# A change to a kernel

A Trainium2 kernel in Tile. Each change is traced through the code before it is run; then its result is given, and at the end why.

## The inputs

From the reference program:

~~~python
D_MODEL = 1024
BATCH = 1
SEQ = 256
DEPTH = 1
N_MIXERS = 2
N_MEM = 256
MEM_HEADS = 4
MEM_HD = 64
SB_HEADS = 12
SB_HD = 64
SB_BLOCK = 128
HG_HEADS = 6
HG_DK = 128
HG_DV = 128
HG_CHUNK = 64
D_FF = 4 * D_MODEL
D_MIX = SB_HEADS * SB_HD + MEM_HEADS * MEM_HD
SB_PROJ = 3 * SB_HEADS * SB_HD + MEM_HEADS * MEM_HD
HG_PROJ = 2 * HG_HEADS * HG_DK + 2 * HG_HEADS * HG_DV + MEM_HEADS * MEM_HD
N_LAYERS_A = (DEPTH + N_MIXERS - 1) // N_MIXERS
N_LAYERS_B = (DEPTH + N_MIXERS - 2) // N_MIXERS
DN_ALPHA = (2 * DEPTH) ** 0.25
DN_BETA = (8 * DEPTH) ** -0.25
LN_EPS = 1e-5
RMS_EPS = 1e-6
DEPTH_2 = 2
N_MLA_LAYERS = (DEPTH_2 + 1) // N_MIXERS
N_HYENA_LAYERS = DEPTH_2 // N_MIXERS
MLA_HEADS = 8
QK_NOPE_DIM = 128
QK_ROPE_DIM = 64
V_HEAD_DIM = 128
Q_LORA_RANK = 384
KV_LORA_RANK = 256
MLA_IN_DIM = Q_LORA_RANK + KV_LORA_RANK + QK_ROPE_DIM
ROPE_THETA = 10000.0
Q_BLOCK = 128
HYENA_ORDER = 2
HYENA_EMB_DIM = 33
HYENA_FILTER_WIDTH = 64
HYENA_FAST_DECAY = 0.3
def setup_inputs(seed=0):
    out = dict(first_inputs(seed))
    for name, value in second_inputs(seed + 1).items():
        if name != "x":
            out[name + "_2"] = value
    return out
def setup_inputs(seed=0):
    import zlib
    import numpy as np
    out = dict(_drawn_inputs(seed))
    spreads = {}
    factors = {'mla_g_q_2': 8.0,
     'mla_g_kv_2': 8.0,
     'hy_freq_2': 4.111,
     'ln1_g_2': 2.675,
     'ln2_g_2': 2.786,
     'ln1_b_2': 6.107,
     'ln2_b_2': 6.551}
    for name, (base, spread) in spreads.items():
        noise = np.random.default_rng([zlib.crc32(name.encode()), seed]).standard_normal(out[name].shape)
        drawn = base * np.exp(spread * noise) if base else spread * noise
        out[name] = __import__('jax').numpy.asarray(drawn.astype(out[name].dtype))
    for name, factor in factors.items():
        out[name] = (out[name] * factor).astype(out[name].dtype)
    return out
~~~

## The kernel

This version passes the check below. Parts that the changes do not touch are left out, as marked.

~~~python
import math
from contextlib import ExitStack
import numpy as np
import concourse.bass as bass
import concourse.tile as tile
from concourse import mybir
from concourse._compat import with_exitstack
F32 = mybir.dt.float32
F32R = mybir.dt.float32r
BF16 = mybir.dt.bfloat16
I32 = mybir.dt.int32
AF = mybir.ActivationFunctionType
ALU = mybir.AluOpType
AX = mybir.AxisListType
PSUM = bass.MemoryType.PSUM
P = 128
S = 256
D = 1024
KT = D // P
LN_EPS = 1e-5
RMS_EPS = 1e-6
ALPHA_1 = 2.0 ** 0.25
ALPHA_2 = 4.0 ** 0.25
SB_PAIRS = 6
FF1_TILES = 32
FF2_TILES = 22
MLA_HEADS = 8
MAGIC = 1.5 * 2.0 ** 23
# ... lines 29 to 31 left out
PI_IN = 3.1415925
RAW_BUFS = 3
SPLIT_BUFS = 5
HY_POOL = 1
WO_POOL = 2
FF2_POOL = (0, 0)
WARM = 12
F4_TAGS = (("f4h0", "f4l0"), ("f4h1", "f4l1"))
@with_exitstack
def block_kernel(ctx, tc, A, out, taps=None):
    nc = tc.nc
    const = ctx.enter_context(tc.tile_pool(name="const", bufs=1))
    xpool = ctx.enter_context(tc.tile_pool(name="xpool", bufs=1))
    wraw = ctx.enter_context(tc.tile_pool(name="wraw", bufs=RAW_BUFS))
    wspl = ctx.enter_context(tc.tile_pool(name="wspl", bufs=SPLIT_BUFS))
    lnp = ctx.enter_context(tc.tile_pool(name="lnp", bufs=1))
    small = ctx.enter_context(tc.tile_pool(name="small", bufs=3))
    accp = ctx.enter_context(tc.tile_pool(name="accp", bufs=1, space=PSUM))
    psp = ctx.enter_context(tc.tile_pool(name="psp", bufs=4, space=PSUM))
    def bank(name="ps"):
        return psp.tile([P, 512], F32, name=name, tag="ps")
    def acc_bank(b, h, name="acc"):
        return accp.tile([P, 512], F32, name=f"{name}{b}{h}", tag=f"acc{b}{h}")
    def acc_banks():
        return [[acc_bank(b, h) for h in range(2)] for b in range(2)]
    def split(hi, lo, src, eng=nc.vector):
        nc.scalar.activation(hi, src, AF.Copy)
        eng.tensor_tensor(lo, src, hi.bitcast(F32), op=ALU.subtract)
    norm = {"inst": None, "after": 0}
    def raw_tile():
        return wraw.tile([P, 1024], F32, name="wraw", tag="wraw")
    share = {"every": 0, "n": 0}
    def weights(ap, dst=None):
        share["n"] += 1
        eng = nc.gpsimd if share["every"] and share["n"] % share["every"] == 0 else nc.vector
        n = ap.shape[-1]
        raw = raw_tile()
        hi, lo = dst or [wspl.tile([P, 1024], F32R, name=t, tag=t) for t in ("whi", "wlo")]
        norm["load"] = nc.sync.dma_start(raw[:, :n], ap)
        with ExitStack() as es:
            if norm["after"] > 0:
                norm["after"] -= 1
                es.enter_context(tc.issue_after(norm["inst"].ins))
            split(hi[:, :n], lo[:, :n], raw[:, :n], eng)
        return hi, lo
    def gemm_b(ps, w, off, x, kts):
        wh, wl = w
        xh, xl = x
        seq = ([(wh, xh, k) for k in range(kts)] + [(wl, xh, k) for k in range(kts)]
               + [(wh, xl, k) for k in range(kts)])
        for i, (a, m, k) in enumerate(seq):
            nc.tensor.matmul(ps, a[:, off + k * P:off + (k + 1) * P], m[:, k, :],
                             start=i == 0, stop=i == len(seq) - 1)
    def mm3(ps, a, m, start, stop):
        (ah, al), (mh, ml) = a, m
        nc.tensor.matmul(ps, ah, mh, start=start, stop=False)
        nc.tensor.matmul(ps, al, mh, start=False, stop=False)
        nc.tensor.matmul(ps, ah, ml, start=False, stop=stop)
    def gemm_a(acc, b, h, act, w, start, stop):
        (ah, al), (wh, wl) = act, w
        tb, nh = slice(b * P, (b + 1) * P), slice(h * 512, (h + 1) * 512)
        mm3(acc[b][h], (ah[:, tb], al[:, tb]), (wh[:, nh], wl[:, nh]), start, stop)
    ident = const.tile([P, P], F32, name="ident")
    ones = const.tile([P, 1], F32, name="ones")
    nc.vector.memset(ones, 1.0)
    mhalf = const.tile([P, 2], F32, name="mhalf")
    nc.vector.memset(mhalf, -0.5)
    halfpi = const.tile([P, 1], F32, name="halfpi")
    nc.vector.memset(halfpi, math.pi / 2)
    def range_reduce(dst, src, n, shift):
        nc.vector.tensor_scalar(n, src, 1.0 / (2 * math.pi), shift, op0=ALU.mult, op1=ALU.add)
        nc.vector.tensor_scalar(n, n, MAGIC, None, op0=ALU.add)
        nc.vector.tensor_scalar(n, n, MAGIC, None, op0=ALU.subtract)
        nc.vector.scalar_tensor_tensor(dst, n, -TWO_PI_1, src, op0=ALU.mult, op1=ALU.add)
        nc.vector.scalar_tensor_tensor(dst, n, -TWO_PI_2, dst, op0=ALU.mult, op1=ALU.add)
        nc.vector.scalar_tensor_tensor(dst, n, -TWO_PI_3, dst, op0=ALU.mult, op1=ALU.add)
        off = 2 * math.pi * shift
        nc.vector.tensor_scalar(dst, dst, PI_IN - off, -PI_IN - off, op0=ALU.min, op1=ALU.max)
    def ln_load(pool, g, b, tags=("ln_g", "ln_b")):
        gb = [pool.tile([P, D], F32, name=t, tag=t) for t in tags]
        for t, ap in zip(gb, (g, b)):
            nc.sync.dma_start(t, bass.AP(tensor=ap.tensor, offset=ap.offset, ap=[[0, P], [1, D]]))
        return gb
    def ln_block(b, acc, x, gb, alpha, last):
# ... lines 116 to 118 left out
        st = small.tile([P, 2, 6], F32, name="ln_st", tag="ln_st")
        for h, sl in enumerate(halves):
            nc.vector.scalar_tensor_tensor(s[:, sl], s[:, sl], alpha, acc[b][h], op0=ALU.mult, op1=ALU.add)
            nc.vector.bn_stats(st[:, h, :], s[:, sl])
        mv = small.tile([P, 2], F32, name="ln_mv", tag="ln_mv")
        nc.vector.bn_aggr(mv, st)
        rs = small.tile([P, 1], F32, name="ln_rs", tag="ln_rs")
        nc.vector.tensor_scalar(rs, mv[:, 1:2], LN_EPS, None, op0=ALU.add)
        nc.gpsimd.tensor_tensor(rs, rs, mhalf[:, :1], op=ALU.pow)
        for sl in halves:
            nc.vector.scalar_tensor_tensor(s[:, sl], s[:, sl], mv[:, 0:1], g[:, sl],
                                           op0=ALU.subtract, op1=ALU.mult)
        for h, sl in enumerate(halves):
            norm["inst"] = nc.vector.scalar_tensor_tensor(s[:, sl], s[:, sl], rs, bb[:, sl],
                                                          op0=ALU.mult, op1=ALU.add)
            if last:
                nc.sync.dma_start(out[b * P:(b + 1) * P, sl], s[:, sl])
                continue
            ps = bank("ln_t")
            for k in range(4):
                kk = 4 * h + k
                nc.tensor.transpose(ps[:, k * P:(k + 1) * P], s[:, kk * P:(kk + 1) * P], ident)
            pv = ps.rearrange("p (k t) -> p k t", k=4)
            kb = (slice(None), slice(4 * h, 4 * h + 4), slice(b * P, (b + 1) * P))
            split(x[0][kb], x[1][kb], pv)
    def new_x():
        return (xpool.tile([P, KT, S], F32R, name="xh", tag="xh"),
                xpool.tile([P, KT, S], F32R, name="xl", tag="xl"))
    def first_mm(b, x, ws, utok):
        ps = bank("f4")
        tb = slice(b * P, (b + 1) * P)
        seq = []
        for k0 in (0, 4):
            for j in (0, 1):
                seq += [(0, j, k) for k in range(k0, k0 + 4)]
        seq += [(1, 0, k) for k in range(KT)]
        for i, (xi, wi, k) in enumerate(seq):
            o = (k % 2) * 512
            nc.tensor.matmul(ps, x[xi][:, k, tb], ws[k // 2][wi][:, o:o + 512],
                             start=i == 0, stop=i == len(seq) - 1)
        nc.scalar.activation(utok[:, b, :], ps, AF.Copy)
    def first_pair(utok, i, ps=None):
        ps = bank("f4t") if ps is None else ps
        for j in range(2):
            for b in range(2):
                c = (2 * i + j) * P
                nc.tensor.transpose(ps[:, j * S + b * P:j * S + (b + 1) * P], utok[:, b, c:c + P], ident)
        return ps[:, :S], ps[:, S:]
    TAIL = 4
    class Down:
        def __init__(self, total, tail=TAIL):
            self.acc, self.n, self.head, self.pend = None, 0, total - tail, []
        def add(self, act, wap):
            w = weights(wap)
            if self.acc is None:
                self.acc = acc_banks()
            if self.n >= self.head:
                self.pend.append((act, w))
            else:
                for b in range(2):
                    for h in range(2):
                        gemm_a(self.acc, b, h, act, w, self.n == 0, False)
            self.n += 1
        def tail(self, b):
            for h in range(2):
                for i, (act, w) in enumerate(self.pend):
                    gemm_a(self.acc, b, h, act, w, False, i == len(self.pend) - 1)
        def end(self, gb, alpha, first, room=None):
            last = first is None
            x = utok = ws = None
            self.tail(0)
            if not last:
                x = new_x()
                utok = lnp.tile([P, 2, 512], F32, name="utok", tag="utok")
            ln_block(0, self.acc, x, gb, alpha, last)
            if not last:
                room = room or [None] * 4
                ws = [weights(first[i], room[i]) for i in range(4)]
            self.tail(1)
            if not last:
                first_mm(0, x, ws, utok)
            with tc.issue_after(norm["inst"].ins):
                ln_block(1, self.acc, x, gb, alpha, last)
            if not last:
                first_mm(1, x, ws, utok)
                norm["after"] = 6
            return x, utok
    def spare(pool, tags):
        room = []
        for pair in tags:
            hi, lo = (pool.tile([P, 2, 1024], F32R, name=t, tag=t) for t in pair)
            room += [(hi[:, i], lo[:, i]) for i in range(2)]
        return room
    def softmax(pool, z, scale, scale_ap):
        z = z.rearrange("p (b s) -> p b s", b=2)
        nm = small.tile([P, 2], F32, name="sm_nm", tag="sm_nm")
        nc.vector.tensor_reduce(nm, z, axis=AX.X, op=ALU.max, negate=True)
        if scale_ap is None:
            nc.vector.tensor_scalar(nm, nm, scale, None, op0=ALU.mult)
        else:
            nc.vector.tensor_tensor(nm, nm, scale_ap, op=ALU.mult)
        p = pool.tile([P, 2, S], F32, name="sm_p", tag="sm_p", bufs=2)
        sm = small.tile([P, 2], F32, name="sm_s", tag="sm_s")
        for b in range(2):
            nc.scalar.activation(p[:, b, :], z[:, b, :], AF.Exp, bias=nm[:, b:b + 1],
                                 scale=scale if scale_ap is None else scale_ap[:, b:b + 1],
                                 accum_out=sm[:, b:b + 1])
        nc.vector.reciprocal(sm, sm)
# ... lines 227 to 229 left out
    def softmax_t(pool, p, tps):
        for m in range(2):
            for b in range(2):
                o = (m * 2 + b) * P
                nc.tensor.transpose(tps[:, o:o + P], p[:, b, m * P:(m + 1) * P], ident)
        pt = pool.tile([P, 2, S], F32, name="sm_pt", tag="sm_pt", bufs=2)
        nc.scalar.activation(pt, tps.rearrange("p (m t) -> p m t", m=2), AF.Copy)
        return pt
    def act_split(pool, ps, tag, bufs):
        hi = pool.tile([P, S], F32R, name=tag + "h", tag=tag + "h", bufs=bufs)
        lo = pool.tile([P, S], F32R, name=tag + "l", tag=tag + "l", bufs=bufs)
        split(hi, lo, ps)
        return hi, lo
    def tap(name):
        if taps and name in taps:
            nc.sync.dma_start(taps[name], xt)
    xt = xpool.tile([P, 2, D], F32, name="xt", tag="xt")
    x = new_x()
    ph = ctx.enter_context(ExitStack())
    p1 = ph.enter_context(tc.tile_pool(name="p1", bufs=1))
    def load_fm(raw, src, dst, k, n):
        rv = raw[:, :n * S].rearrange("p (k t) -> p k t", k=n)
        nc.sync.dma_start(rv, src[:, k:k + n, :])
        split(dst[0][:, k:k + n, :], dst[1][:, k:k + n, :], rv)
    zero = p1.tile([P, 512], BF16, name="zero")
    nc.vector.memset(zero, 0.0)
    ps = bank("warm")
    for _ in range(WARM):
        nc.tensor.matmul(ps, zero[:, :P], zero, start=True, stop=True)
    v_sb = p1.tile([P, 2, 768], F32, name="v_sb")
    vcols = ((0, 512), (512, 768))
    acc = acc_banks()
    pieces = {0: 1, 1: 1, 2: 2, 4: 2, 6: 2}
    for k in range(KT):
        if k in pieces:
            load_fm(p1.tile([P, 2 * S], F32, name="x_raw", tag="x_raw", bufs=2), A["x_fm"], x, k, pieces[k])
        w = weights(A["w_v"][k])
        for b in range(2):
            tb = slice(b * P, (b + 1) * P)
            for h, (n0, n1) in enumerate(vcols):
                mm3(acc[b][h][:, :n1 - n0], (x[0][:, k, tb], x[1][:, k, tb]),
                    (w[0][:, n0:n1], w[1][:, n0:n1]), k == 0, k == KT - 1)
    for b in range(2):
        for h, (n0, n1) in enumerate(vcols):
            nc.vector.tensor_copy(v_sb[:, b, n0:n1], acc[b][h][:, :n1 - n0])
    nc.sync.dma_start(ident, A["c_ident"])
    identb = p1.tile([P, P], BF16, name="identb")
    nc.vector.tensor_copy(identb, ident)
    maskf = p1.tile([P, P + 1], F32, name="maskf")
    nc.sync.dma_start(maskf, A["c_mask"])
    maskb = p1.tile([P, P + 1], BF16, name="maskb")
    nc.vector.tensor_copy(maskb, maskf)
    reset = p1.tile([P, 385], F32, name="reset")
    nc.vector.memset(reset, 0.0)
    nc.vector.memset(reset[:, 128:129], 1.0)
    memx = (p1.tile([P, KT, S], F32R, name="mh"), p1.tile([P, KT, S], F32R, name="ml"))
    vm = p1.tile([P, 2, S], F32, name="vm")
    qk, mix = {}, {}
    def proj(name, wap, src, bufs):
        w = weights(wap)
        ps = bank("proj")
        gemm_b(ps[:, :S], w, 0, src, KT)
        t = p1.tile([P, S], F32, name=name, tag=name[:2], bufs=bufs)
        nc.scalar.activation(t, ps[:, :S], AF.Copy)
        qk[name] = t
    def u_q(i):
        proj(f"q_{i}", A["w_qk"][i], x, 3)
    def u_k(i):
        proj(f"k_{i}", A["w_qk"][6 + i], x, 3)
    def u_qm(i):
        proj(f"mq{i}", A["w_qk"][12 + i], x, 2)
    def u_km(i):
        proj(f"mk{i}", A["w_mk"][i], memx, 2)
    def u_mem():
        for k in (0, 4):
            load_fm(raw_tile(), A["mem_fm"], memx, k, 4)
    def u_vm():
        wv = [weights(A["w_mv"][i]) for i in range(2)]
        for b in range(2):
            ps = bank("vm")
            tb = slice(b * P, (b + 1) * P)
            for k in range(KT):
                w, o = wv[k // 4], (k % 4) * S
                mm3(ps[:, :S], (memx[0][:, k, tb], memx[1][:, k, tb]), (w[0][:, o:o + S], w[1][:, o:o + S]),
                    k == 0, k == KT - 1)
            nc.vector.tensor_copy(vm[:, b, :], ps[:, :S])
    class Stick:
        pv = None
        def __init__(self, head):
            self.h, self.pair, self.hh = head, head // 2, head % 2
        def scores(self):
            r = slice(64 * self.hh, 64 * self.hh + 64)
            q, k = qk[f"q_{self.pair}"], qk[f"k_{self.pair}"]
            z = acc_bank(0, self.hh, "z")
            nc.tensor.matmul(z[:, 0:129], q[r, 0:P], k[r, 0:129], start=True, stop=False)
            nc.tensor.matmul(z[:, 0:129], identb, maskb, start=False, stop=True)
            nc.tensor.matmul(z[:, 129:385], q[r, P:S], k[r, :], start=True, stop=False)
            nc.tensor.matmul(z[:, 257:385], identb, maskb[:, :P], start=False, stop=True)
            w = p1.tile([P, 385], F32, name="sb_w", tag="sb_w", bufs=2)
            stay = p1.tile([P, 385], F32, name="sb_stay", tag="sb_stay", bufs=2)
            nc.scalar.activation(stay, z[:, :385], AF.Sigmoid, scale=-0.125)
            nc.scalar.activation(w, z[:, :385], AF.Sigmoid, scale=0.125)
            later = p1.tile([P, 385], F32, name="sb_later", tag="sb_later", bufs=2)
            nc.vector.tensor_tensor_scan(later[:, 384:0:-1], stay[:, 384:0:-1], reset[:, 384:0:-1], 1.0,
                                         op0=ALU.mult, op1=ALU.max)
            nc.vector.tensor_tensor(w[:, :384], w[:, :384], later[:, 1:385], op=ALU.mult)
            self.w = w
        def turn(self):
            tps = acc_bank(1, 0, "wt")
            for i, o in enumerate((0, 129, 257)):
                nc.tensor.transpose(tps[:, i * P:(i + 1) * P], self.w[:, o:o + P], ident)
            self.wt = p1.tile([P, 384], F32, name="sb_wt", tag="sb_wt", bufs=2)
            nc.scalar.activation(self.wt, tps[:, :384], AF.Copy)
        def values(self):
            if self.hh == 0:
                Stick.pv = acc_bank(1, 1, "pv")
            o = Stick.pv
            c = slice(self.h * 64, self.h * 64 + 64)
            r = slice(64 * self.hh, 64 * self.hh + 64)
            nc.tensor.matmul(o[r, :S], v_sb[:, 0, c], self.wt[:, :S], start=True, stop=False)
            nc.tensor.matmul(o[r, P:S], v_sb[:, 1, c], self.wt[:, S:], start=False, stop=True)
            if self.hh == 1:
                mix[self.pair] = act_split(p1, o[:, :S], f"mix{self.pair}", 1)
    class Mem:
        pv = None
        def __init__(self, head):
            self.h, self.pair, self.hh = head, head // 2, head % 2
        def scores(self):
            r = slice(64 * self.hh, 64 * self.hh + 64)
            q, k = qk[f"mq{self.pair}"], qk[f"mk{self.pair}"]
            z = bank("mz")
            for b in range(2):
                nc.tensor.matmul(z[:, b * S:(b + 1) * S], q[r, b * P:(b + 1) * P], k[r, :],
                                 start=True, stop=True)
            self.p = softmax(p1, z, 0.125, None)
        def turn(self):
            self.pt = softmax_t(p1, self.p, bank("mt"))
        def values(self):
            if self.hh == 0:
                Mem.pv = bank("mo")
            o = Mem.pv
            r = slice(64 * self.hh, 64 * self.hh + 64)
            c = slice(self.h * 64, self.h * 64 + 64)
            for m in range(2):
                nc.tensor.matmul(o[r, :S], vm[:, m, c], self.pt[:, m, :], start=m == 0, stop=m == 1)
            if self.hh == 1:
                mix[6 + self.pair] = act_split(p1, o[:, :S], f"mix{6 + self.pair}", 1)
    def pipeline(heads, filler):
        heads[0].scores()
        for i, hd in enumerate(heads):
            if i + 1 < len(heads):
                heads[i + 1].scores()
            for f, *a in filler.get(i, []):
                f(*a)
            hd.turn()
            if i:
                heads[i - 1].values()
        heads[-1].values()
    dn = Down(8)
    def u_dn(k):
        dn.add(mix[k], A["w_out"][k])
    u_q(0), u_k(0), u_q(1)
    filler = {0: [(u_k, 1)], 8: [(u_k, 5), (u_mem,)], 9: [(u_km, 0)], 10: [(u_qm, 0)], 11: [(u_vm,)],
              12: [(u_km, 1), (u_qm, 1)], 13: [(u_dn, 0)], 14: [(u_dn, 1), (u_dn, 2)], 15: [(u_dn, 3)]}
    for p in range(2, SB_PAIRS):
        filler[2 * p - 3] = [(u_q, p)]
        filler.setdefault(2 * p - 2, []).insert(0, (u_k, p))
    filler[8] = [(u_k, 5), (u_mem,)]
    gb = []
    def u_late():
        with tc.issue_after(norm["load"].ins):
            nc.sync.dma_start(xt, A["x_tm"])
            gb.extend(ln_load(p1, A["ln_mix_g"], A["ln_mix_b"]))
    filler[5].append((u_late,))
    pipeline([Stick(h) for h in range(12)] + [Mem(h) for h in range(4)], filler)
    for k in range(4, 8):
        u_dn(k)
    x, utok = dn.end(gb, ALPHA_1, A["w_up_f"], spare(p1, F4_TAGS))
    ph.close()
    tap("t_mix")
    rs = ctx.enter_context(ExitStack())
    rope = rs.enter_context(tc.tile_pool(name="rope", bufs=1))
    ph = ctx.enter_context(ExitStack())
    p2 = ph.enter_context(tc.tile_pool(name="p2", bufs=1))
    gb = ln_load(p2, A["ln_ffn_g"], A["ln_ffn_b"])
    dn = Down(FF1_TILES)
    def ff1_mm(j):
        w = weights(A["w_up"][j - 4])
        ps = bank("up")
        gemm_b(ps[:, :S], w, 0, x, KT)
        return ps[:, :S]
    def ff1_act(ps):
        h = p2.tile([P, S], F32, name="h", tag="h", bufs=2)
        nc.scalar.activation(h, ps, AF.Relu)
        nc.vector.tensor_tensor(h, h, h, op=ALU.mult)
        return act_split(p2, h, "h", 7)
    cosT = rope.tile([P, S], F32, name="cosT")
    sinT = rope.tile([P, S], F32, name="sinT")
    f_hl = const.tile([P, 2, P], F32R, name="f_hl")
    def rope_tables():
        posi = p2.tile([P, S], I32, name="posi")
        pp = A["positions"]
        nc.sync.dma_start(posi, bass.AP(tensor=pp.tensor, offset=pp.offset, ap=[[0, P], [1, S]]))
        invf = p2.tile([P, 2], F32, name="invf")
        nc.sync.dma_start(invf, A["c_rope"])
        ang = p2.tile([P, S], F32, name="ang")
        nc.vector.tensor_copy(ang, posi)
        nc.vector.tensor_scalar(ang, ang, invf[:, 0:1], None, op0=ALU.mult)
        for dst, shift, bias in ((sinT, 0.0, 0.0), (cosT, 0.25, halfpi)):
            n = p2.tile([P, S], F32, name="rr_n", tag="rr_n", bufs=2)
            red = p2.tile([P, S], F32, name="rr_d", tag="rr_d", bufs=2)
# ... lines 441 to 443 left out
    def filter_mlp():
        zT = p2.tile([33, S], F32, name="f_z")
        w1 = p2.tile([33, 64], F32, name="f_w1")
        w2 = p2.tile([64, 64], F32, name="f_w2")
        w3 = p2.tile([64, P], F32, name="f_w3")
        vec = p2.tile([P, 4], F32, name="f_vec")
        for t, n in ((zT, "c_pos"), (w1, "hy_fw1"), (w2, "hy_fw2"), (w3, "hy_fw3"), (vec, "hy_vec")):
            nc.sync.dma_start(t, A[n])
        cur = zT
        for i, (w, m) in enumerate(((w1, 64), (w2, 64), (w3, P))):
            ps = bank("f_h")
            nc.tensor.matmul(ps[:m, :S], w, cur, start=True, stop=True)
            a = p2.tile([P, S], F32, name="f_a", tag="f_a")
            nc.vector.tensor_scalar(a[:m], ps[:m, :S], vec[:m, i:i + 1], vec[:m, 3:4],
                                    op0=ALU.add, op1=ALU.mult)
            n = p2.tile([P, S], F32, name="rr_n", tag="rr_n", bufs=2)
            r = p2.tile([P, S], F32, name="rr_d", tag="rr_d", bufs=2)
            range_reduce(r[:m], a[:m], n[:m], 0.0)
            h = p2.tile([P, S], F32, name="f_hh", tag="f_hh", bufs=2)
# ... lines 463 to 465 left out
        hx = p2.tile([P, 2, P], F32R, name="f_hx")
        cur = cur.rearrange("p (i b) -> p b i", b=2)
        nc.scalar.activation(hx, cur, AF.Copy)
        nc.vector.tensor_tensor(f_hl, cur, hx.bitcast(F32), op=ALU.subtract)
        nc.vector.tensor_copy(f_hl[0:64], hx[0:64].bitcast(F32))
# ... lines 471 to 473 left out
    for i in range(2):
        for ps in first_pair(utok, i):
            ready.append(ff1_act(ps))
    for i in range(FF1_TILES):
        if i + 5 < FF1_TILES:
            ready.append(ff1_act(ff1_mm(i + 5)))
        dn.add(ready[i], A["w_down"][order[i]])
        if i == 3:
            rope_tables()
        if i >= 6 and i % 4 == 2:
            next(mlp, None)
    x, utok = dn.end(gb, ALPHA_1, A["mla_w_in_f"], spare(p2, F4_TAGS))
    ph.close()
    tap("t_ffn")
    ph = ctx.enter_context(ExitStack())
    p3 = ph.enter_context(tc.tile_pool(name="p3", bufs=1))
    gqk = p3.tile([P, 5], F32, name="gqk")
    nc.sync.dma_start(gqk, A["mla_g"])
    ch = p3.tile([P, 5, S], F32R, name="ch")
    cl = p3.tile([P, 5, S], F32R, name="cl")
    sq = p3.tile([P, S], F32, name="sq")
    rope_in = p3.tile([P, 5, S], F32, name="rope_in")
    rope_sw = p3.tile([P, 5, S], F32, name="rope_sw")
    rope_h = p3.tile([P, 5, S], F32R, name="rope_h")
    rope_l = p3.tile([P, 5, S], F32R, name="rope_l")
    def c_mm(nt):
        w = weights(A["mla_w_in"][nt - 4])
        ps = bank("c")
        gemm_b(ps[:, :S], w, 0, x, KT)
        return ps[:, :S]
    def c_act(nt, ps):
        nc.scalar.activation(ch[:, nt, :], ps, AF.Copy, scale=gqk[:, nt:nt + 1])
        nc.vector.scalar_tensor_tensor(cl[:, nt, :], ps, gqk[:, nt:nt + 1], ch[:, nt, :].bitcast(F32),
                                       op0=ALU.mult, op1=ALU.subtract)
# ... lines 508 to 514 left out
    nc.scalar.activation(sq, c4, AF.Square)
    nc.scalar.activation(rope_in[:, 4, :], c5, AF.Copy)
    rq = p3.tile([P, 2], F32, name="rq")
    rkv = p3.tile([P, 2], F32, name="rkv")
    def rms_scales():
        for b in range(2):
            for dst, cs in ((rkv, slice(384, 512)), (rq, slice(0, 384))):
                junk = p3.tile([P, 384], F32, name="junk", tag="junk", bufs=2)
                nc.scalar.activation(junk[:, :cs.stop - cs.start], utok[:, b, cs], AF.Square,
                                     accum_out=dst[:, b:b + 1])
        ps = bank("ss")
        for b in range(2):
            nc.tensor.matmul(ps[:, b:b + 1], sq[:, b * P:(b + 1) * P], ones, start=True, stop=True)
        nc.vector.tensor_tensor(rkv, rkv, ps[:, :2], op=ALU.add)
        for dst, n in ((rkv, 256), (rq, 384)):
# ... lines 530 to 534 left out
    for i in range(2):
        w = weights(A["w_uq_r"][i])
        for j in range(2):
            ps = bank("qr")
            gemm_b(ps[:, :S], w, j * 384, cq, 3)
            nc.scalar.activation(rope_in[:, 2 * i + j, :], ps[:, :S], AF.Copy)
    rms_scales()
    for q in range(4):
        s0 = (q ^ 1) * 32
        nc.gpsimd.dma_start(rope_sw[q * 32:(q + 1) * 32], rope_in[s0:s0 + 32])
    ps = bank("rb")
    for b in range(2):
        rcol = p3.tile([P, P], F32, name="rcol", tag="rcol", bufs=2)
        nc.vector.tensor_copy(rcol, rkv[:, b:b + 1].to_broadcast([P, P]))
        nc.tensor.transpose(ps[:, b * P:(b + 1) * P], rcol, ident)
    rbc = p3.tile([P, S], F32, name="rbc")
    nc.scalar.activation(rbc, ps[:, :S], AF.Copy)
    uq, uk = {}, {}
    qn, kn, oT = {}, {}, {}
    def mla_proj(h):
        if h >= MLA_HEADS:
            return
        if h % 2 == 0:
            uq[h // 2] = weights(A["w_uq_n"][h // 2])
        if h % 4 == 0:
            uk[h // 4] = weights(A["w_ukv_k"][h // 4])
        ps = bank("qn")
        gemm_b(ps[:, :S], uq[h // 2], (h % 2) * 384, cq, 3)
        qn[h] = act_split(p3, ps[:, :S], "qn", 3)
        ps = bank("kn")
        gemm_b(ps[:, :S], uk[h // 4], (h % 4) * 256, ckv, 2)
        t = p3.tile([P, S], F32, name="kt", tag="kt", bufs=2)
# ... lines 567 to 570 left out
    v_mla = p3.tile([P, 2, D], F32, name="v_mla")
# ... lines 572 to 578 left out
    def rotate(i):
        nc.vector.tensor_tensor(rope_in[:, i, :], rope_in[:, i, :], cosT, op=ALU.mult)
        nc.vector.tensor_tensor(rope_sw[:, i, :], rope_sw[:, i, :], sinT, op=ALU.mult)
        nc.vector.tensor_tensor(rope_in[:, i, :], rope_in[:, i, :], rope_sw[:, i, :], op=ALU.add)
        split(rope_h[:, i, :], rope_l[:, i, :], rope_in[:, i, :])
    rotate(4)
    rotate(0)
    class Latent:
        def __init__(self, head):
            self.h, self.own = head, head < 5
        def scores(self):
            h = self.h
            r = slice(64 * (h % 2), 64 * (h % 2) + 64)
            z = acc_bank(0, h % 2, "z3") if self.own else bank("z3")
            for b in range(2):
                tb = slice(b * P, (b + 1) * P)
                zb = z[:, b * S:(b + 1) * S]
                mm3(zb, [t[:, tb] for t in qn[h]], kn[h], True, False)
                mm3(zb, [t[r, h // 2, tb] for t in (rope_h, rope_l)],
                    [t[r, 4, :] for t in (rope_h, rope_l)], False, True)
            self.p = softmax(p3, z, None, rq)
        def turn(self):
            self.pt = softmax_t(p3, self.p, acc_bank(1, 0, "pt3") if self.own else bank("pt3"))
        def values(self):
            h = self.h
            o = acc_bank(1, 1, "o3") if self.own else bank("o3")
            for m in range(2):
                nc.tensor.matmul(o[:, :S], v_mla[:, m, h * P:(h + 1) * P], self.pt[:, m, :],
                                 start=m == 0, stop=m == 1)
            oT[h] = act_split(p3, o[:, :S], "oT", 8)
    dn = Down(8)
    def u_wo(k):
        dn.add(oT[k], A["mla_w_o"][k])
    gb = ln_load(p3, A["ln1_g"][0], A["ln1_b"][0])
    filler = {i: [(mla_proj, i + 2)] for i in range(6)}
    for i in range(1, 4):
        filler[2 * i - 2].append((rotate, i))
    filler[6] = [(u_wo, 0), (u_wo, 1)]
    filler[7] = [(u_wo, 2), (u_wo, 3)]
    pipeline([Latent(h) for h in range(MLA_HEADS)], filler)
# ... lines 619 to 623 left out
    tap("t_mla")
    def dwconv(dst, ps, w3, lead=False):
        if lead:
            nc.vector.tensor_scalar(dst, ps, w3[:, 1:2], None, op0=ALU.mult)
        else:
            norm["act"] = nc.scalar.activation(dst, ps, AF.Copy, scale=w3[:, 1:2])
        nc.vector.scalar_tensor_tensor(dst[:, 1:], ps[:, :S - 1], w3[:, 0:1], dst[:, 1:],
                                       op0=ALU.mult, op1=ALU.add)
        norm["dve"] = nc.vector.scalar_tensor_tensor(dst[:, :S - 1], ps[:, 1:S], w3[:, 2:3], dst[:, :S - 1],
                                                     op0=ALU.mult, op1=ALU.add)
    keep = ctx.enter_context(tc.tile_pool(name="keep", bufs=1))
    Kf = keep.tile([P, 2, 2, 2, D], F32, name="Kf")
    C = slice(None)
    dft = {}
    def load_dft(nm):
        shape = list(A[nm].shape)
        hi = keep.tile(shape, F32R, name=nm + "h")
        lo = keep.tile(shape, F32R, name=nm + "l")
        raw = raw_tile()
        n = shape[1] * shape[2] * shape[3]
        rv = raw[:, :n].rearrange("p (a b c) -> p a b c", a=2, b=2)
        nc.sync.dma_start(rv, A[nm])
        split(hi, lo, rv)
        dft[nm] = (hi, lo)
    def hyena_filter(flt):
        st = {"hl": f_hl}
        def load(o, c):
            cs = slice(c * 512, (c + 1) * 512)
            wfb = flt.tile([P, 2, 512], F32, name="f_wfb", tag="f_wfb")
            nc.sync.dma_start(wfb, A["hy_fw_out"][:, o, :, cs])
            st["dec"] = flt.tile([P, 2, 512], F32, name="f_dec", tag="f_dec")
            nc.sync.dma_start(st["dec"], A["c_decay"][:, :, cs])
            st["d"] = flt.tile([1, 512], F32, name="f_d", tag="f_d")
            nc.sync.dma_start(st["d"], A["hy_d"][:, o, cs])
            for j, op in enumerate((ALU.add, ALU.subtract)):
                wpm = flt.tile([P, 512], F32, name="f_wpm", tag="f_wpm", bufs=2)
                nc.gpsimd.tensor_tensor(wpm, wfb[:, 0], wfb[:, 1], op=op)
                st["wh", j] = flt.tile([P, 512], F32R, name="f_wh", tag="f_wh", bufs=2)
                st["wl", j] = flt.tile([P, 512], F32R, name="f_wl", tag="f_wl", bufs=2)
                split(st["wh", j], st["wl", j], wpm)
        def taps_of(j, b):
            if b == 0:
                st["ah"] = flt.tile([P, 2, 512], F32R, name="f_ah", tag="f_ah")
                st["al"] = flt.tile([P, 2, 512], F32R, name="f_al", tag="f_al")
            ps = bank("f_f")
            nc.tensor.matmul(ps, st["hl"][:, b], st["wh", j], start=True, stop=False)
            nc.tensor.matmul(ps, st["hl"][:, b], st["wl", j], start=False, stop=True)
            at = flt.tile([P, 512], F32, name="f_at", tag="f_at", bufs=2)
            nc.vector.tensor_tensor(at, ps, st["dec"][:, b], op=ALU.mult)
            if j == 0 and b == 0:
                nc.vector.tensor_tensor(at[0:1], at[0:1], st["d"], op=ALU.add)
            split(st["ah"][:, b], st["al"][:, b], at)
        def spectrum_of(o, c, j):
            cs = slice(c * 512, (c + 1) * 512)
            fh, fl = dft["c_fwd"]
            eo = []
            for b in range(2):
                ps = bank("f_k")
                mm3(ps, (fh[:, b, j], fl[:, b, j]), (st["ah"][:, b], st["al"][:, b]), True, True)
                t = flt.tile([P, 512], F32, name="f_eo", tag=f"f_eo{b}")
                nc.scalar.activation(t, ps, AF.Copy)
                eo.append(t)
            for i, op in enumerate((ALU.add, ALU.subtract)):
                nc.gpsimd.tensor_tensor(Kf[:, o, i, j, cs], eo[0], eo[1], op=op)
# ... lines 688 to 694 left out
    def conv_ffn(layer, x, utok, nxt, side):
        with ExitStack() as es:
            pf = es.enter_context(tc.tile_pool(name=f"pf{layer}", bufs=1))
            todo = side(es.enter_context(tc.tile_pool(name="flt", bufs=1))) if side else []
            per = -(-len(todo) // (FF2_TILES - 5))
            wc = lnp.tile([P, 2 * FF2_TILES, 3], F32, name="wc", tag="wc")
# ... lines 701 to 704 left out
            def mm(nt):
                w = weights(A["ffn_w_up"][layer, nt])
                ps = bank("up")
                gemm_b(ps[:, :S], w, 0, x, KT)
                return ps[:, :S]
            def act(j, pss):
                ts = []
                for i in range(2):
                    t = pf.tile([P, S], F32, name=f"t{i}", tag=f"t{i}", bufs=2)
                    dwconv(t, pss[i], wc[:, j + i * FF2_TILES, :])
                    ts.append(t)
                ta, tg = ts
                nc.scalar.activation(tg, tg, AF.Silu)
                nc.vector.tensor_tensor(ta, ta, tg, op=ALU.mult)
                return act_split(pf, ta, "h", 5)
            def up(j):
                return act(j, [mm(2 * (j - 2) + i) for i in range(2)])
# ... lines 722 to 736 left out
    p4 = ph.enter_context(tc.tile_pool(name="p4", bufs=1))
    ws = lnp.tile([P, 24, 3], F32, name="ws")
    nc.sync.dma_start(ws, A["hy_w_short"])
    g1 = p4.tile([P, 2, D], F32, name="g1", tag="g1")
    g2 = p4.tile([P, KT, S], F32, name="g2", tag="g2")
    def hy_mm(nt):
        w = weights(A["hy_w_in"][nt - 4])
        ps = bank("hin")
        gemm_b(ps[:, :S], w, 0, x, KT)
        return ps[:, :S]
    def hy_time(nt0, pss):
        tp = acc_bank(1, nt0 // 2 % 2, "hyt")
        pv = tp.rearrange("p (b c) -> p b c", b=2)
        for i in range(2):
            u = p4.tile([P, S], F32, name="u", tag="u", bufs=6)
            dwconv(u, pss[i], ws[:, nt0 + i, :], nt0 < 4)
            uv = u.rearrange("p (i b) -> p b i", b=2)
            for b in range(2):
                nc.tensor.transpose(pv[:, b, i * P:(i + 1) * P], uv[:, b, :], ident)
        return pv
    def new_z():
        return (p4.tile([P, 2, 512], F32R, name="zh", tag="zh", bufs=2),
                p4.tile([P, 2, 512], F32R, name="zl", tag="zl", bufs=2))
    def v_fin(z, i, nt0, pss):
        cc = slice(i * 256, (i + 1) * 256)
        hi, lo, src = z[0][:, :, cc], z[1][:, :, cc], hy_time(nt0, pss)
        if nt0 < 4:
            nc.vector.tensor_copy(hi, src)
            nc.vector.tensor_tensor(lo, src, hi.bitcast(F32), op=ALU.subtract)
        else:
            split(hi, lo, src)
    def g1_fin(i, pss):
        nc.scalar.activation(g1[:, :, i * 256:(i + 1) * 256], hy_time(8 + 2 * i, pss), AF.Copy)
    def g2_fin(i, pss):
        for j in range(2):
            dwconv(g2[:, 2 * i + j, :], pss[j], ws[:, 16 + 2 * i + j, :])
    def pair_mm(nt):
        return [hy_mm(nt), hy_mm(nt + 1)]
    def spectrum(o, c, z, own):
        cs = slice(c * 512, (c + 1) * 512)
        fh, fl = dft["c_fwd"]
        W = p4.tile([P, 2, 2, 512], F32, name="spec_w", tag="spec_w")
        Q = p4.tile([P, 2, 2, 512], F32, name="spec_q", tag="spec_q")
        for j in range(2):
            eo = []
            for b in range(2):
                ps = acc_bank(j, b, "X") if own else bank("X")
                mm3(ps, (fh[:, b, j], fl[:, b, j]), (z[0][:, b], z[1][:, b]), True, True)
                eo.append(ps)
            ev = p4.tile([P, 512], F32, name="ev", tag="ev", bufs=2)
            nc.scalar.activation(ev, eo[0], AF.Copy)
            for i, op in enumerate((ALU.add, ALU.subtract)):
                nc.vector.tensor_tensor(W[:, i, j], ev, eo[1], op=op)
        for i in range(2):
# ... lines 791 to 798 left out
    def new_y():
        return (p4.tile([P, 2, 2, 512], F32R, name="yh", tag="yh"),
                p4.tile([P, 2, 2, 512], F32R, name="yl", tag="yl"))
    def late():
        es = ExitStack()
        for k in ("act", "dve"):
            es.enter_context(tc.issue_after(norm[k].ins))
        return es
    def even_odd(q, w):
        y = new_y()
        with late():
            for t in (q, w):
                nc.vector.tensor_tensor(t[:, 1, 1], t[:, 0, 0], t[:, 1, 0], op=ALU.add)
                nc.vector.tensor_tensor(t[:, 0, 0], t[:, 0, 0], t[:, 1, 0], op=ALU.subtract)
            for j, t in enumerate((q, w)):
                split(y[0][:, 0, j], y[1][:, 0, j], t[:, 1, 1])
                split(y[0][:, 1, j], y[1][:, 1, j], t[:, 0, 0])
        return y
    def both(q, w):
        y = new_y()
        with late():
            for i in range(2):
                for j, t in enumerate((q, w)):
                    split(y[0][:, i, j], y[1][:, i, j], t[:, i, 0])
        return y
    def back1(c, y):
        yh, yl = y
        ih, il = dft["c_inv1"]
        cs = slice(c * 512, (c + 1) * 512)
        nz = new_z()
        for b in range(2):
            ps = bank("y1")
            for j in range(2):
                mm3(ps, (ih[:, b, j], il[:, b, j]), (yh[:, b, j], yl[:, b, j]), j == 0, j == 1)
            zt = p4.tile([P, 512], F32, name="ev", tag="ev", bufs=2)
            nc.vector.tensor_tensor(zt, ps, g1[:, b, cs], op=ALU.mult)
            split(nz[0][:, b], nz[1][:, b], zt)
        return nz
    FJ = [(0, 0), (0, 1), (1, 0), (1, 1)]
    def back2(c, y):
# ... lines 839 to 841 left out
        for q in range(4):
            qs = slice(q * P, (q + 1) * P)
            ps = bank("y2")
            for n, (i, j) in enumerate(FJ):
                mm3(ps[:, :S], (yh[:, i, j, qs], yl[:, i, j, qs]), (ih[:, i, j], il[:, i, j]),
                    n == 0, n == 3)
            t = p4.tile([P, S], F32, name="u", tag="u", bufs=6)
            nc.vector.tensor_tensor(t, ps[:, :S], g2[:, 4 * c + q, :], op=ALU.mult)
            split(nz[0][:, q, :], nz[1][:, q, :], t)
        return nz
    share["every"] = HY_POOL
    z0, z1 = new_z(), new_z()
    va = [hy_mm(4)]
    fa = first_pair(utok, 0, acc_bank(0, 0, "f4t"))
    fb = first_pair(utok, 1, acc_bank(0, 1, "f4t"))
    va += [hy_mm(5)]
    v_fin(z0, 0, 0, fa)
    vb = [hy_mm(6)]
    v_fin(z0, 1, 2, fb)
    vb += [hy_mm(7)]
    s0 = spectrum(0, 0, z0, True)
    v_fin(z1, 0, 4, va)
    ga = pair_mm(8)
# ... lines 865 to 870 left out
    z0 = back1(0, y)
    s1 = spectrum(0, 1, z1, True)
    gb_ = pair_mm(14)
    g1_fin(2, ga)
# ... lines 875 to 879 left out
    z1 = back1(1, y)
    s0 = spectrum(1, 0, z0, True)
    ga = pair_mm(20)
    g2_fin(1, gb_)
# ... lines 884 to 887 left out
    z0 = back2(0, y)
    s1 = spectrum(1, 1, z1, False)
    share["every"] = WO_POOL
    dn = Down(8)
# ... lines 892 to 903 left out
def _tiles(w):
    k, n = w.shape
    return w.reshape(k // P, P, n // P, P).transpose(2, 1, 0, 3).reshape(n // P, P, k)
def _rows(w):
    return w.reshape(w.shape[0] // P, P, w.shape[1])
def _feature_major(x):
    return x.reshape(S, KT, P).transpose(2, 1, 0)
def _group(t, g):
    n, p, c = t.shape
    return t.reshape(n // g, g, p, c).transpose(0, 2, 1, 3).reshape(n // g, p, g * c)
def _first(w):
    return _group(_rows(w), 2)
def _shape_constants():
    f32 = np.float32
    c = {}
    c["c_ident"] = np.eye(P, dtype=f32)
    t, s = np.arange(P)[:, None], np.arange(P + 1)[None, :]
    c["c_mask"] = np.where(s >= t, f32(-1e30), f32(0.0)).astype(f32)
    tt, ff = np.arange(S)[:, None], np.arange(S)[None, :]
    th = np.pi * (((2 * ff + 1) * tt) % (4 * S)).astype(np.float64) / (2 * S)
    cs = np.stack([np.cos(th), -np.sin(th)], 1)[:, :, :P]
    c["c_fwd"] = cs.reshape(P, 2, 2, P).astype(f32)
    inv = cs.transpose(2, 1, 0) / S
    c["c_inv1"] = inv.reshape(P, 2, P, 2).transpose(0, 3, 1, 2).astype(f32)
    c["c_inv2"] = np.stack([inv, inv * (1.0 - 2.0 * (np.arange(S) % 2))], 1).astype(f32)
    inv = (f32(1.0) / (f32(10000.0) ** (np.arange(0, 64, 2, dtype=f32) / f32(64)))).astype(f32)
    sign = np.where((np.arange(P) // 32) % 2 == 0, f32(-1), f32(1))
    c["c_rope"] = np.stack([np.tile(inv, 4), sign], 1).astype(f32)
    lin = np.linspace(0.0, 1.0, S, dtype=f32)[:, None]
    w = (f32(2.0 * math.pi) * np.arange(S, dtype=f32)[:, None] / f32(S)).astype(f32)
    f = np.linspace(1e-4, 15, 16, dtype=f32)[None, :]
    fw = (f * w).astype(f32)
    pos = np.concatenate([lin, np.cos(fw), -np.sin(fw)], -1).astype(f32)
    c["c_pos"] = pos.T
    deltas = np.abs(np.linspace(math.log(0.3) / 1e-2, math.log(1.5) / 1e-2, D, dtype=f32))
    dec = np.exp((-lin * deltas).astype(f32)).astype(f32)
    c["c_decay"] = dec.reshape(P, 2, D)
    return c
def _prepare(i):
# ... lines 943 to 946 left out
    w = i["w_in_sb"][0]
    a["w_qk"] = np.concatenate([_tiles(w[:, :1536]), _tiles(w[:, 2304:])])
    a["w_v"] = _rows(w[:, 1536:2304])
    w = i["w_mem_kv"][0]
# ... lines 951 to 989 left out
def kernel(**inputs):
    import concourse.bacc as bacc
    from concourse.bass_utils import run_bass_kernel_spmd
    arrays = _prepare({k: np.asarray(v) for k, v in inputs.items()})
    nc = bacc.Bacc("TRN2", target_bir_lowering=False, num_devices=1)
    A = {k: nc.dram_tensor(k, v.shape, mybir.dt.from_np(v.dtype), kind="ExternalInput").ap()
         for k, v in arrays.items()}
    out = nc.dram_tensor("out_0_dram", (S, D), F32, kind="ExternalOutput").ap()
    with tile.TileContext(nc) as tc:
        block_kernel(tc, A, out)
    r = run_bass_kernel_spmd(nc, [arrays], core_ids=[0])
    return r.results[0]["out_0_dram"].reshape(1, S, D)
~~~

## The check

Each version is built for the chip and then run in the instruction-level simulator with its race detector on. The run must end, and the outputs must be finite and agree with the reference within bounds. A version can fail by a data race, a semaphore race, a deadlock, NaN or inf, wrong values, a read of memory that it has not written, or a refusal by the build. The simulator fills memory that was never written with NaN and refuses most reads of bytes that still belong to an earlier tile. Tile gives a tile its slot at its first write; tiles of one tag take their slots in the order in which the code first writes them, while other ready work may be reordered; a deadlock over slots is found when the kernel is built.

## Change 1, to the kernel above

~~~diff
--- before.py
+++ after.py
@@ -273,15 +273,20 @@
         for h, (n0, n1) in enumerate(vcols):
             nc.vector.tensor_copy(v_sb[:, b, n0:n1], acc[b][h][:, :n1 - n0])
     nc.sync.dma_start(ident, A["c_ident"])
-    identb = p1.tile([P, P], BF16, name="identb")
-    nc.vector.tensor_copy(identb, ident)
-    maskf = p1.tile([P, P + 1], F32, name="maskf")
-    nc.sync.dma_start(maskf, A["c_mask"])
-    maskb = p1.tile([P, P + 1], BF16, name="maskb")
-    nc.vector.tensor_copy(maskb, maskf)
-    reset = p1.tile([P, 385], F32, name="reset")
+    reset = p1.tile([P, 2, 3, 129], F32, name="reset")
     nc.vector.memset(reset, 0.0)
-    nc.vector.memset(reset[:, 128:129], 1.0)
+    for hh in range(2):
+        for g in (0, 2):
+            nc.vector.tensor_copy(reset[:, hh, g, :P], ident)
+    stays = [p1.tile([P, 2, 3, 129], F32, name=f"sb_stay{i}") for i in range(2)]
+    for t in stays:
+        nc.vector.memset(t[:, :, :, P:], 0.0)
+        nc.vector.memset(t[:, :, 1, P:], 1.0)
+    keys = [[p1.tile([P, 2, S], F32R, name=f"k{t}{i}") for t in "hl"] for i in range(2)]
+    for ts in keys:
+        for t in ts:
+            nc.vector.memset(t[64:, 0, :].bitcast(F32), 0.0)
+            nc.vector.memset(t[:64, 1, :].bitcast(F32), 0.0)
     memx = (p1.tile([P, KT, S], F32R, name="mh"), p1.tile([P, KT, S], F32R, name="ml"))
     vm = p1.tile([P, 2, S], F32, name="vm")
     qk, mix = {}, {}
@@ -292,10 +297,19 @@
         t = p1.tile([P, S], F32, name=name, tag=name[:2], bufs=bufs)
         nc.scalar.activation(t, ps[:, :S], AF.Copy)
         qk[name] = t
+    def proj_mm(wap):
+        w = weights(wap)
+        ps = bank("proj")
+        gemm_b(ps[:, :S], w, 0, x, KT)
+        return ps[:, :S]
     def u_q(i):
-        proj(f"q_{i}", A["w_qk"][i], x, 3)
+        qk["q", i] = act_split(p1, proj_mm(A["w_qk"][i]), "sbq", 3)
     def u_k(i):
-        proj(f"k_{i}", A["w_qk"][6 + i], x, 3)
+        ps = proj_mm(A["w_qk"][6 + i])
+        kh, kl = keys[i % 2]
+        for hh in range(2):
+            r = slice(64 * hh, 64 * hh + 64)
+            split(kh[r, hh, :], kl[r, hh, :], ps[r])
     def u_qm(i):
         proj(f"mq{i}", A["w_qk"][12 + i], x, 2)
     def u_km(i):
@@ -314,42 +328,42 @@
                     k == 0, k == KT - 1)
             nc.vector.tensor_copy(vm[:, b, :], ps[:, :S])
     class Stick:
-        pv = None
-        def __init__(self, head):
-            self.h, self.pair, self.hh = head, head // 2, head % 2
+        def __init__(self, pair):
+            self.pair = pair
         def scores(self):
-            r = slice(64 * self.hh, 64 * self.hh + 64)
-            q, k = qk[f"q_{self.pair}"], qk[f"k_{self.pair}"]
-            z = acc_bank(0, self.hh, "z")
-            nc.tensor.matmul(z[:, 0:129], q[r, 0:P], k[r, 0:129], start=True, stop=False)
-            nc.tensor.matmul(z[:, 0:129], identb, maskb, start=False, stop=True)
-            nc.tensor.matmul(z[:, 129:385], q[r, P:S], k[r, :], start=True, stop=False)
-            nc.tensor.matmul(z[:, 257:385], identb, maskb[:, :P], start=False, stop=True)
-            w = p1.tile([P, 385], F32, name="sb_w", tag="sb_w", bufs=2)
-            stay = p1.tile([P, 385], F32, name="sb_stay", tag="sb_stay", bufs=2)
-            nc.scalar.activation(stay, z[:, :385], AF.Sigmoid, scale=-0.125)
-            nc.scalar.activation(w, z[:, :385], AF.Sigmoid, scale=0.125)
-            later = p1.tile([P, 385], F32, name="sb_later", tag="sb_later", bufs=2)
-            nc.vector.tensor_tensor_scan(later[:, 384:0:-1], stay[:, 384:0:-1], reset[:, 384:0:-1], 1.0,
-                                         op0=ALU.mult, op1=ALU.max)
-            nc.vector.tensor_tensor(w[:, :384], w[:, :384], later[:, 1:385], op=ALU.mult)
+            q, k = qk["q", self.pair], keys[self.pair % 2]
+            late, early = acc_bank(0, 0, "z"), acc_bank(0, 1, "z")
+            mm3(early[:, :S], [t[:, :P] for t in q], [t[:, :, :P] for t in k], True, True)
+            mm3(late, [t[:, P:] for t in q], [t for t in k], True, True)
+            ze = early[:, :S].rearrange("p (h s) -> p h s", h=2)
+            zl = late.rearrange("p (h g s) -> p h g s", h=2, g=2)
+            stay = stays[self.pair % 2]
+            w = p1.tile([P, 2, 3, P], F32, name="sb_w", tag="sb_w", bufs=2)
+            for t, sc in ((stay, -0.125), (w, 0.125)):
+                nc.scalar.activation(t[:, :, 0, :P], ze, AF.Sigmoid, scale=sc)
+                nc.scalar.activation(t[:, :, 1:, :P], zl, AF.Sigmoid, scale=sc)
+            later = p1.tile([P, 2, 3, 129], F32, name="sb_later", tag="sb_later", bufs=2)
+            flat = [t.rearrange("p h g s -> p (h g s)")[:, ::-1] for t in (later, stay, reset)]
+            nc.vector.tensor_tensor_scan(flat[0], flat[1], flat[2], 0.0, op0=ALU.mult, op1=ALU.max)
+            nc.vector.tensor_tensor(w, w, later[:, :, :, 1:], op=ALU.mult)
             self.w = w
         def turn(self):
-            tps = acc_bank(1, 0, "wt")
-            for i, o in enumerate((0, 129, 257)):
-                nc.tensor.transpose(tps[:, i * P:(i + 1) * P], self.w[:, o:o + P], ident)
-            self.wt = p1.tile([P, 384], F32, name="sb_wt", tag="sb_wt", bufs=2)
-            nc.scalar.activation(self.wt, tps[:, :384], AF.Copy)
+            first, second = acc_bank(1, 0, "wt"), bank("wt1")
+            for hh in range(2):
+                for g, ps, c in ((0, first, 2 * hh), (1, first, 2 * hh + 1), (2, second, hh)):
+                    nc.tensor.transpose(ps[:, c * P:(c + 1) * P], self.w[:, hh, g, :], ident)
+            self.wt = [p1.tile([P, 2, n], F32, name=f"sb_wt{n}", tag=f"sb_wt{n}", bufs=2) for n in (S, P)]
+            for t, ps, n in zip(self.wt, (first, second), (2 * S, S)):
+                nc.scalar.activation(t, ps[:, :n].rearrange("p (h t) -> p h t", h=2), AF.Copy)
         def values(self):
-            if self.hh == 0:
-                Stick.pv = acc_bank(1, 1, "pv")
-            o = Stick.pv
-            c = slice(self.h * 64, self.h * 64 + 64)
-            r = slice(64 * self.hh, 64 * self.hh + 64)
-            nc.tensor.matmul(o[r, :S], v_sb[:, 0, c], self.wt[:, :S], start=True, stop=False)
-            nc.tensor.matmul(o[r, P:S], v_sb[:, 1, c], self.wt[:, S:], start=False, stop=True)
-            if self.hh == 1:
-                mix[self.pair] = act_split(p1, o[:, :S], f"mix{self.pair}", 1)
+            o = acc_bank(1, 1, "pv")
+            for b in range(2):
+                for hh in range(2):
+                    c = slice((2 * self.pair + hh) * 64, (2 * self.pair + hh) * 64 + 64)
+                    r = slice(64 * hh, 64 * hh + 64)
+                    nc.tensor.matmul(o[r, b * P:S], v_sb[:, b, c], self.wt[b][:, hh, :],
+                                     start=b == 0, stop=b == 1)
+            mix[self.pair] = act_split(p1, o[:, :S], f"mix{self.pair}", 1)
     class Mem:
         pv = None
         def __init__(self, head):
@@ -388,20 +402,17 @@
     dn = Down(8)
     def u_dn(k):
         dn.add(mix[k], A["w_out"][k])
-    u_q(0), u_k(0), u_q(1)
-    filler = {0: [(u_k, 1)], 8: [(u_k, 5), (u_mem,)], 9: [(u_km, 0)], 10: [(u_qm, 0)], 11: [(u_vm,)],
-              12: [(u_km, 1), (u_qm, 1)], 13: [(u_dn, 0)], 14: [(u_dn, 1), (u_dn, 2)], 15: [(u_dn, 3)]}
-    for p in range(2, SB_PAIRS):
-        filler[2 * p - 3] = [(u_q, p)]
-        filler.setdefault(2 * p - 2, []).insert(0, (u_k, p))
-    filler[8] = [(u_k, 5), (u_mem,)]
+    u_q(0), u_k(0), u_q(1), u_k(1)
+    filler = {p - 2: [(u_q, p), (u_k, p)] for p in range(2, SB_PAIRS)}
+    filler |= {4: [(u_mem,), (u_km, 0), (u_qm, 0)], 5: [(u_vm,)], 6: [(u_km, 1), (u_qm, 1)],
+               7: [(u_dn, 0)], 8: [(u_dn, 1), (u_dn, 2)], 9: [(u_dn, 3)]}
     gb = []
     def u_late():
         with tc.issue_after(norm["load"].ins):
             nc.sync.dma_start(xt, A["x_tm"])
             gb.extend(ln_load(p1, A["ln_mix_g"], A["ln_mix_b"]))
-    filler[5].append((u_late,))
-    pipeline([Stick(h) for h in range(12)] + [Mem(h) for h in range(4)], filler)
+    filler[2].append((u_late,))
+    pipeline([Stick(p) for p in range(SB_PAIRS)] + [Mem(h) for h in range(4)], filler)
     for k in range(4, 8):
         u_dn(k)
     x, utok = dn.end(gb, ALPHA_1, A["w_up_f"], spare(p1, F4_TAGS))
@@ -917,8 +928,6 @@
     f32 = np.float32
     c = {}
     c["c_ident"] = np.eye(P, dtype=f32)
-    t, s = np.arange(P)[:, None], np.arange(P + 1)[None, :]
-    c["c_mask"] = np.where(s >= t, f32(-1e30), f32(0.0)).astype(f32)
     tt, ff = np.arange(S)[:, None], np.arange(S)[None, :]
     th = np.pi * (((2 * ff + 1) * tt) % (4 * S)).astype(np.float64) / (2 * S)
     cs = np.stack([np.cos(th), -np.sin(th)], 1)[:, :, :P]
~~~

### Trace

1. Hunks in order.
 - Setup: `identb`, `maskf`, `maskb` go. `reset` becomes [P,2,3,129]. Two persistent `stays` and four persistent F32R `keys` tiles appear, all in `p1`.
 - Projections: `proj_mm` is new. `u_q` uses tags `sbqh`/`sbql` with three slots, and `u_k` splits into half-zero key tiles.
 - `Stick`: one object per head pair. It touches banks acc00, acc01, acc10, acc11, one `ps` bank, and tags `sb_w`, `sb_later`, `sb_wt256`, `sb_wt128`.
 - Schedule: 10 pipeline entries instead of 16, with new filler indices.
 - Constants: `c_mask` is removed. No printed line reads it any more.

2. Are the keys fully written? `t[64:, 0, :]` and `t[:64, 1, :]` are zeroed. `u_k` writes `kh[r, hh, :]`, which is rows 0-63 at hh=0 and rows 64-127 at hh=1. The four quarters cover the tile. Contracting 128 rows of q with half 0 gives only the even head, and half 1 gives the odd head. The zero rows survive because `u_k` never touches them.

3. Do the score layouts match? `late` takes 2*256 = 512 fp32 columns, exactly one 2 KiB bank. Column h*256+s reads back through `(h g s)` with g=2, s=128. `early` takes 2*128 columns, read as `(h s)`. The three-term `mm3` starts and stops in each bank, and the banks are different tags. The moving operands keep a [2, n] free shape against a flat output; the element counts agree (256 and 512). The Trainium skill does not state a shape-equality rule there, so nothing is concluded from it.

4. Does the scan reproduce the mask? It starts at h=1, g=2, column 128 with state 0; stay is 0 and reset is 0, giving 0.
 - Row t=5: columns 127..6 stay 0. At column 5, `reset` from `ident` is 1, so the state is 1. Columns 4..0 multiply stays. The product `w[s]*later[s+1]` is 0 for s>=5, and w[4]*1 at s=4.
 - The g=1 pad has stay 1, so the product passes from key 128 to key 127, as it must.
 - The pads of g=0 and of h=0, g=2 have stay 0, which isolates the segments.
 - Last row t=127: w[127] meets the pad value 0, which is masked, and w[126] meets 1.
 The strict causal rule holds without the mask matmul.

5. Are all 774 scan elements written? `stay` gets :P from the two activations per pair and column 128 from the memsets. `reset` gets a full memset, then `ident`, whose DMA precedes it in dependency. `later` is wholly written by the scan, and `w` by g=0 and g=1:. The reversed view `[:, ::-1]` runs over 773..0; the earlier code already used step -1 on this instruction.

6. Turn. Columns c = 0,1,2,3 of `first` are (h0,g0),(h0,g1),(h1,g0),(h1,g1), so `wt[0][:, hh]` is keys 0-127 against queries 0-255. `second` holds g=2 for both heads, so `wt[1][:, hh]` is keys 128-255 against queries 128-255. The values matmuls write 256 and 128 columns respectively, which matches.

7. Do two open groups in acc11 clobber each other? Order: b=0 hh=0 start on partitions 0-63, b=0 hh=1 start on 64-127, then b=1 without start on each. The Trainium skill (PSUM page) makes the clear per bank and per 32-partition quadrant, and says groups in different quadrants are independent. The second start clears only quadrants 2 and 3, so both sums survive.

8. Schedule.
 - i=0: scores 0 and 1, then q2/k2 into keys[0], after scores(0) read it.
 - i=3: scores(4), then q5/k5 into keys[1], after scores(3).
 - i=4: scores(5), then memory, mk0, mq0. i=5: Mem(0).scores finds both; `vm` follows.
 - i=6: Mem(1).scores, mk1/mq1, values(5). i=7: Mem(2).scores, then `u_dn(0)` takes the four acc banks, whose last Stick use is values(5), already issued.
 - Mix 6 and 7 come from values 7 and 9, before `u_dn(6)` and `u_dn(7)`.
 - q has three slots and at most three are live. `sb_w` and both wt tags have two slots, and each third tile comes after the last read of the first. No slot cycle appears.

9. Does SBUF still hold? Removed bytes per partition: 256 + 516 + 258 + 1540, plus 3*2*1540 = 9240 for w/stay/later, 2*1536 = 3072 for wt, and 6*1024 = 6144 for q and k: 21,026. Added: reset 3096, stays 6192, keys 4*2048 = 8192, sbq 6*1024 = 6144, `sb_w` 6144, `sb_later` 6192, wt 4096+2048 = 6144: 42,104. Growth is 21,078 bytes, so the total matters.

10. Unchanged `p1` tags: zero 1024, v_sb 6144, x_raw 4096, memx 16384, vm 2048, mq/mk 4096, mix 16*1024 = 16384, sm_p 4096, sm_pt 4096, ln_g/ln_b 8192, and `spare(p1, F4_TAGS)` 4*8192 = 32768. Sum: 99,328. With the new tags, `p1` is 141,432.

11. Pools open beside it: xpool 3*8192 = 24576; wraw 3*4096 = 12288; wspl 2*5*4096 = 40960; const about 1.6 KiB with `f_hl` and `ident`; lnp at least utok 4096 plus wc 528 and ws 288; small about 0.6 KiB. Sum about 84,984. `ln_block` and `softmax` are partly left out; further tiles could only add.

12. Total: 84,984 + 141,432 = 226,416 bytes. The Trainium skill (SBUF page) gives 224 KiB active and about 208 KiB usable once the DMA-descriptor scratch is taken, which is 212,992 bytes. The excess is about 13,400 bytes. Before the change the same sum is 84,984 + 99,328 + 21,026 = 205,338, which fits with some 7.6 KB to spare, so the count is consistent with the passing version. Leaving out lnp and small altogether still gives about 220,900.

13. Could sharing rescue it? Tags reserve their slots for the life of the pool, and `p1` stays open until `ph.close()` after `dn.end`. `stays`, `keys` and `reset` have distinct names, so they do not share slots, and the `f4` tags are separate from all of them. `RAW_BUFS` and `SPLIT_BUFS` are unchanged. Only an allocator allowed the full 229,376 bytes would take 226,416.

14. Weighing. The arithmetic of masks, groups, layouts and schedule closes. The space sum does not: `p1` with its neighbours passes the usable partition by about 13 KB on every schedule, and this is met at build time, before any run. The remaining doubt is the exact usable limit. The forecast is a refusal by the build for lack of SBUF space.

Verdict before the run: the build refuses it (chance of passing: 27 in 100).

### Result

The version was refused by the build.

~~~text
ValueError: Not enough space for pool "p1" with 138.15625 kb per partition, max_allocated=0 in MemoryType.SB. There was 124.875 kb per partition left
  Pool allocated at kernel.py:249
  line 1008, in kernel: block_kernel(tc, A, out)
~~~

## Trying a fix

Steps 9 to 12 found it: pool "p1" asks for 138.15625 kb, which is step 10's 141,432 bytes plus 40 of padding, against 124.875 kb left. A repair owes 13.28125 kb; `memx` is dead before `spare` fills F4_TAGS, so they can share slots.

~~~diff
--- before.py
+++ after.py
@@ -288,5 +288,6 @@
             nc.vector.memset(t[64:, 0, :].bitcast(F32), 0.0)
             nc.vector.memset(t[:64, 1, :].bitcast(F32), 0.0)
-    memx = (p1.tile([P, KT, S], F32R, name="mh"), p1.tile([P, KT, S], F32R, name="ml"))
+    memx = (p1.tile([P, KT, S], F32R, name="mh", tag="f4h0"),
+            p1.tile([P, KT, S], F32R, name="ml", tag="f4l0"))
     vm = p1.tile([P, 2, S], F32, name="vm")
     qk, mix = {}, {}
~~~

Two 8192-byte slots vanish, so `p1` falls to 122.15625 kb, 2.71875 kb under the room. `u_mem` writes `memx` first; its last reads, in `u_km(1)`, come before `dn.end` writes the `f4h0` and `f4l0` tiles, so no slot cycle forms. The remaining risk is a fault the refusal hid: the F32 memsets of F32R keys, or the two groups open in acc11. Their arithmetic holds, so a pass is likelier. Chance of passing: 83 in 100.

The patched version passed the check.

The run confirms that with `memx` in the `f4h0` and `f4l0` slots `p1` fits and the outputs agree, though the patched version was not run on a chip. The patch cures the fault and keeps the change whole. It adds one ordering: the first spare weights wait for the last reads of `memx`, which come well before `dn.end`. The tags of `F4_TAGS[1]` have the same size and the same late use.

## Why change 1 failed

The deciding rule is that every tag of a pool reserves its slots as long as the pool is open, while tiles of one tag share them. It comes from how Tile allocates, and the totals in the message bear it out. Before the change the smaller tiles of `Stick` and its projections left room to keep `memx` and the spare weights side by side.

On a chip. The build refuses this version, so no program exists and nothing reaches a chip.

The trace in hindsight. The forecast was right, by the right cause. Steps 9 to 12 decided it.

Step 12, "The excess is about 13,400 bytes": it is 13,600. Step 10's sum leaves out 40 bytes of padding; the other 136 lie in step 11's estimate or in the limit that step 12 took.

Step 11 estimated `const` and `small` and rested partly on left-out lines. The message agrees with it: if 212,992 bytes are usable, the room left means 85,120 used elsewhere, against its 84,984. The refusal also speaks against the larger limit that step 13 names, since on step 11's figures the version would have fitted in the full 229,376. The layouts, groups and schedule that steps 2 to 8 traced agree with the patched version, which keeps those lines and passes.

To carry over. When a change adds tiles to an SBUF pool or makes them larger, take every tag at the padded size of its largest tile times its slots, add this up over all pools open at that point, and hold the sum against the roughly 208 KiB usable per partition. Tiles whose uses do not overlap in time can share a tag and are then counted once.
